# A change to a kernel

A Trainium2 kernel in Tile. Each change is traced through the code before it is run; then its result is given, and at the end why.

## The inputs

From the reference program:

~~~python
D_MODEL = 1024
BATCH = 1
SEQ = 1024
DEPTH = 2
HEAD_DIM = 64
D_MIX = D_MODEL
N_Q_HEADS = 8
N_KV_HEADS = 2
GQA_GROUP = N_Q_HEADS // N_KV_HEADS
ATTN_W = N_Q_HEADS * HEAD_DIM
KV_W = N_KV_HEADS * HEAD_DIM
N_SG_HEADS = 4
SG_W = N_SG_HEADS * HEAD_DIM
SG_CHUNK = 128
N_CONV_GROUPS = 4
CONV_W = N_CONV_GROUPS * HEAD_DIM
CONV_K = 3
D_FF = 2816
Q_BLOCK = 128
GRID_W = 64
ROPE_THETA = 10000.0
AXIS_DIM = HEAD_DIM // 2
EPS = 1e-6
PROJ_SPLITS = (ATTN_W, KV_W, KV_W, SG_W, SG_W, CONV_W, CONV_W, CONV_W)
PROJ_W = sum(PROJ_SPLITS)
kernel_name = "hybrid_parallel_heads_encoder"
_drawn_inputs = setup_inputs
def setup_inputs(seed: int = 0) -> dict:
    key = jax.random.key(seed)
    ks = jax.random.split(key, 16)
    f32 = jnp.float32
    nrm = lambda k, shape, s: jax.random.normal(k, shape, f32) * s
    res_scale = (2.0 * DEPTH) ** -0.5
    return {
        "x": jax.random.normal(ks[0], (BATCH, SEQ, D_MODEL), f32),
        "norm1_g": 1.0 + nrm(ks[1], (DEPTH, D_MODEL), 0.02),
        "w_in": nrm(ks[2], (DEPTH, D_MODEL, PROJ_W), D_MODEL ** -0.5),
        "q_norm_g": 1.0 + nrm(ks[3], (DEPTH, HEAD_DIM), 0.02),
        "k_norm_g": 1.0 + nrm(ks[4], (DEPTH, HEAD_DIM), 0.02),
        "sg_norm_g": 1.0 + nrm(ks[5], (DEPTH, SG_W), 0.02),
        "sg_w": nrm(ks[6], (DEPTH, N_SG_HEADS, SG_CHUNK, SG_CHUNK), 0.5 * SG_CHUNK ** -0.5),
        "sg_b": 1.0 + nrm(ks[7], (DEPTH, N_SG_HEADS, SG_CHUNK), 0.1),
        "conv_w": nrm(ks[8], (DEPTH, CONV_K, CONV_W), CONV_K ** -0.5),
        "w_out": nrm(ks[9], (DEPTH, D_MIX, D_MODEL), D_MIX ** -0.5 * res_scale),
        "norm2_g": 1.0 + nrm(ks[10], (DEPTH, D_MODEL), 0.02),
        "ffn_w_up": nrm(ks[11], (DEPTH, D_MODEL, 2 * D_FF), D_MODEL ** -0.5),
        "ffn_conv_w": nrm(ks[12], (DEPTH, CONV_K, 2 * D_FF), CONV_K ** -0.5),
        "ffn_w_down": nrm(ks[13], (DEPTH, D_FF, D_MODEL), D_FF ** -0.5 * res_scale),
    }
def setup_inputs(seed=0):
    import zlib
    import numpy as np
    out = dict(_drawn_inputs(seed))
    spreads = {}
    factors = {'norm1_g': 3.778,
     'q_norm_g': 32.478,
     'k_norm_g': 34.12,
     'sg_norm_g': 40.319,
     'norm2_g': 18.286,
     'sg_b': 4.008}
    for name, (base, spread) in spreads.items():
        noise = np.random.default_rng([zlib.crc32(name.encode()), seed]).standard_normal(out[name].shape)
        drawn = base * np.exp(spread * noise) if base else spread * noise
        out[name] = __import__('jax').numpy.asarray(drawn.astype(out[name].dtype))
    for name, factor in factors.items():
        out[name] = (out[name] * factor).astype(out[name].dtype)
    return out
~~~

## The kernel

This version passes the check below. Parts that the changes do not touch are left out, as marked.

~~~python
from contextlib import ExitStack
import concourse.bass as bass
import concourse.tile as tile
from concourse import mybir
from concourse._compat import with_exitstack
from concourse.masks import make_identity
F32 = mybir.dt.float32
F32R = mybir.dt.float32r
AF = mybir.ActivationFunctionType
ALU = mybir.AluOpType
AX = mybir.AxisListType
P = 128
D = 1024
NT = 1024
NB = NT // P
KC = D // P
DFF = 2816
NFF = DFF // P
EPS = 1e-6
C_K, C_SU, C_CB, C_CC, C_CX = 512, 768, 1280, 1536, 1792
FILL = (4.0, 1.5, 3.0)
TAIL = 1
LAG = 2
SLOTS = (0, 1, 3, 4)
QSLOT = 5
CHUNKS = (3, 4, 4)
DW = (
    ("E3", "E4", "E8", "W3", "E1", "E2"), ("H4", "H2"),
    ("E3", "E4", "E8", "W3", "E1", "E2", "E0", "E6"),
)
DA = ("H5", "H3")
DRING = (
    "W1", "W4", "Z0", "Z1", "G0", "G2", "G3", "W2", "W5", "G4", "G1", "G5", "E5", "E7", "E9",
    "G6", "G7", "W0",
)
D_LO = "vvp"
FREE = (0, 6)
D_LO0 = "pvpvpvpvpvpv"
D_T = "p"
D_SUM = "vvvv"
UPRING = ("E0", "E1", "E2", "E6", "E7", "E9", "G6", "G7", "E5")
GK = "W0"
assert 2 * sum(CHUNKS) == NFF
WO_RAW = ("E5", "G1", "G0", "W1")
WO_H = "aaaa"
WO_L = "vpvp"
PRE = 16.0
CW0 = ("E8", "E1", "W0")
KVLEAD = 1
SGB = 3
QT0 = KVLEAD + 7
CWE = ("p", "p")
MANUAL = {mybir.EngineType.DVE, mybir.EngineType.Pool, mybir.EngineType.Activation}
class Trunk:
    def __init__(self, ctx, tc, ins, out):
        self.tc, self.nc, self.out = tc, tc.nc, out
        self.i = ins
        nc = self.nc
        self.sb = ctx.enter_context(tc.tile_pool(name="sb", bufs=1))
        self.sm = ctx.enter_context(tc.tile_pool(name="sm", bufs=1))
        self.ps = ctx.enter_context(
            tc.tile_pool(name="ps", bufs=2, space=bass.MemoryType.PSUM)
        )
        self.n = 0
        self.ident = self.sm.tile([P, P], F32, tag="ident", name="ident")
        make_identity(nc, self.ident)
        self.identr = self.sm.tile([P, P], F32R, tag="identr", name="identr")
        nc.vector.tensor_copy(self.identr, self.ident)
        self.mhalf = self.sm.tile([P, 8], F32, tag="mhalf", name="mhalf")
        nc.gpsimd.memset(self.mhalf, -0.5)
        self.accn = 0
        self.splitn = 0
    def name(self, s):
        self.n += 1
        return f"{s}_{self.n}"
    def slot(self, tag, shape, dt=F32):
        return self.sb.tile([P] + list(shape), dt, tag=tag, name=self.name(tag))
    def S(self, tag, shape=(1024,), dt=F32):
        return self.slot(tag, shape, dt)
    def small(self, tag, shape, dt=F32, bufs=2):
        return self.sm.tile(list(shape), dt, tag=tag, bufs=bufs, name=self.name(tag))
    def big(self, dt=F32):
        return self.ps.tile([P, 1024], dt, tag="big", bufs=2, name=self.name("big"))
    def acc(self, kind=None, dt=F32):
        if kind is None:
            kind = ("pa", "po", "pa", "pf")[self.accn % 4]
            self.accn += 1
        return self.ps.tile(
            [P, 512], dt, tag=kind, bufs=2 if kind == "pa" else 1, name=self.name(kind)
        )
    def copy(self, eng, out, in_):
        nc = self.nc
        if eng == "a":
            nc.scalar.activation(out, in_, AF.Copy)
        elif eng == "v":
            nc.vector.tensor_copy(out, in_)
        else:
            nc.gpsimd.tensor_scalar(
                out=out, in0=in_, scalar1=1.0, scalar2=1.0, op0=ALU.mult, op1=ALU.mult
            )
    def split(self, h, l, src, eh, el):
        self.copy(eh, h, src)
        e = self.nc.vector if el == "v" else self.nc.gpsimd
        e.tensor_tensor(out=l, in0=src, in1=h.bitcast(F32), op=ALU.subtract)
    def rstd(self, ss, n, width=1, tag=""):
        ms = self.small("ms" + tag, [P, width], bufs=2)
        self.nc.gpsimd.tensor_scalar(
            out=ms, in0=ss, scalar1=1.0 / n, scalar2=EPS, op0=ALU.mult, op1=ALU.add
        )
        r = self.small("rs" + tag, [P, width], bufs=3)
        self.nc.gpsimd.tensor_tensor(out=r, in0=ms, in1=self.mhalf[:, 0:width], op=ALU.pow)
        return r
    def mm3(self, out, lh, ll, rh, rl, start, stop):
        mm = self.nc.tensor.matmul
        mm(out, lh, rh, start=start, stop=False)
        mm(out, lh, rl, start=False, stop=False)
        mm(out, ll, rh, start=False, stop=stop)
    def wpiece(self, src, raw, h, l, eh="p", el="p"):
        sh = list(src.shape[1:])
        w = self.S(raw, sh)
        self.nc.sync.dma_start(w, src)
        th, tl = self.S(h, sh, F32R), self.S(l, sh, F32R)
        self.split(th, tl, w, eh, el)
        return th, tl
    def consts(self, L):
        nc, i = self.nc, self.i
        raw = self.S("W4", [2, P])
        nc.gpsimd.memset(raw, 0.0)
        fw = i["ffn_conv_w"][L]
        for k in range(2):
            nc.sync.dma_start(
                raw[44 * k : 44 * k + 44, 0, :], fw[k].rearrange("(m c) -> m c", c=P)
            )
        nc.sync.dma_start(raw[0:44, 1, :], fw[2].rearrange("(m c) -> m c", c=P))
        nc.sync.dma_start(
            raw[88:94, 0, :], i["conv_w"][L].rearrange("k (j c) -> (k j) c", c=P)
        )
        nc.sync.dma_start(raw[94:98, 0, :], i["sg_b"][L])
        pt = self.acc()
        for j in range(2):
            nc.tensor.transpose(pt[:, j * P : (j + 1) * P], raw[:, j, :], self.ident)
# ... lines 142 to 148 left out
        gs = self.small("gs", [P, 384], bufs=1)
        nc.sync.dma_start(gs[:, 0:64], i["q_norm_g"][L].partition_broadcast(P))
        nc.sync.dma_start(gs[:, 64:128], i["k_norm_g"][L].partition_broadcast(P))
        nc.sync.dma_start(gs[:, 128:384], i["sg_norm_g"][L].partition_broadcast(P))
        self.gs = gs
    def fcw(self, m, k):
        if m >= NFF:
            return self.csth[:, k, m - NFF : m - NFF + 1]
        o = (0, 44, 128)[k] + m
        return self.cst[:, o : o + 1]
    def ropetabs(self):
        nc = self.nc
        cs = self.S("W4", [2, 8, 64])
        nc.sync.dma_start(cs[:, 0], self.i["cos_tab"].rearrange("(b p) c -> p b c", p=P))
        nc.sync.dma_start(cs[:, 1], self.i["sin_tab"].rearrange("(b p) c -> p b c", p=P))
        res = []
        for n, tag in ((0, "Z0"), (1, "Z1")):
# ... lines 166 to 175 left out
            gv = g.rearrange("p (x s f) -> p x s f", x=2, s=2)
            tv = t[:, 1].rearrange("p b (x s f) -> p b x s f", x=2, s=2)
            sv = cs[:, 1].rearrange("p b (x s f) -> p b x s f", x=2, s=2)
            for x in range(2):
                for s in range(2):
                    nc.vector.tensor_tensor(
                        out=tv[:, :, x, s, :],
                        in0=sv[:, :, x, s, :],
                        in1=gv[:, x, 1 - s, :].unsqueeze(1).to_broadcast([P, 8, 16]),
# ... lines 185 to 188 left out
    def load_g(self, g, tag):
        t = self.slot(tag, [D])
        self.nc.sync.dma_start(t, g.partition_broadcast(P))
        return t
    def alloc_hT(self):
        tags = [p[hl] for hl in range(2) for p in self.hreg]
        return [self.slot(t, [KC, 512], F32R) for t in tags]
    def norm_a(self, b, xt, g, tags):
        nc = self.nc
        xs = self.S(tags[b % 2])
        ss = self.small("ss", [P, 1], bufs=4)
        nc.scalar.activation(xs, xt, AF.Square, accum_out=ss)
        r = self.rstd(ss, D, tag="x")
        nc.vector.scalar_tensor_tensor(
            out=xs, in0=xt, scalar=r, in1=g, op0=ALU.mult, op1=ALU.mult
        )
        return xs
    def norm_b(self, b, xs, hT):
# ... lines 207 to 212 left out
        h, l = hT[b // 4], hT[2 + b // 4]
        s = slice((b % 4) * P, (b % 4 + 1) * P)
        pv = pt.rearrange("p (k t) -> p k t", k=KC)
        self.nc.scalar.activation(h[:, :, s], pv, AF.Copy)
        nc.vector.tensor_tensor(
            out=l[:, :, s], in0=pv, in1=h[:, :, s].bitcast(F32), op=ALU.subtract
        )
    def hblk(self, hT, b, k):
        s = slice((b % 4) * P, (b % 4 + 1) * P)
        return hT[b // 4][:, k, s], hT[2 + b // 4][:, k, s]
    def tok_mm(self, acc, hT, b, W, kper):
        for k in range(KC):
            lh, ll = self.hblk(hT, b, k)
            wh, wl = W[k // kper]
            self.mm3(acc, lh, ll, wh[:, k % kper, :], wl[:, k % kper, :], k == 0, k == KC - 1)
    def chan_mm_steps(self, acc, hT, half, W):
        wh, wl = W
        mm = self.nc.tensor.matmul
        for k in range(KC):
            h, l = hT[half][:, k, :], hT[2 + half][:, k, :]
            for j, (a, b) in enumerate(((wh, h), (wh, l), (wl, h))):
                mm(acc, a[:, k, :], b, start=k + j == 0, stop=k == KC - 1 and j == 2)
                if k < KC - 1 or j < 2:
                    yield
    def chan_mm(self, acc, hT, half, W):
        wh, wl = W
        for k in range(KC):
            self.mm3(
                acc, wh[:, k, :], wl[:, k, :], hT[half][:, k, :], hT[2 + half][:, k, :],
                k == 0, k == KC - 1,
            )
    def w_cols(self, L, c0, n):
        return self.i["w_in"][L][:, c0 : c0 + n].rearrange("(k p) c -> p k c", p=P)
    def load_wsv(self, L, js=range(4)):
        v = self.w_cols(L, C_SU, 512)
        raws = ("E8", "E9", "G6", "W0") if L == 0 else ("E8", "E9", "E8", "E9")
        for j in js:
            self.wsv[j] = self.wpiece(
                v[:, 2 * j : 2 * j + 2, :], raws[j], f"E{j}", f"E{4 + j}",
                *(("a", "v") if L == 0 and j % 2 == 0 else ("p", "p")),
            )
    def susv(self, L, b, hT):
# ... lines 255 to 271 left out
    def load_sgw(self, L):
        nc = self.nc
        ws = self.S("W4", [4, P])
        nc.sync.dma_start(ws, self.i["sg_w"][L].rearrange("h p q -> p h q"))
        pt = self.acc()
        for h in range(4):
            nc.tensor.transpose(pt[:, h * P : (h + 1) * P], ws[:, h, :], self.ident)
        t = self.S("W2", [2, 4, P], F32R)
        pv = pt.rearrange("p (h q) -> p h q", h=4)
        nc.scalar.activation(t[:, 0], pv, AF.Copy)
        nc.vector.tensor_tensor(out=t[:, 1], in0=pv, in1=t[:, 0].bitcast(F32), op=ALU.subtract)
        self.wst = t
    def sg_half(self, half):
        nc = self.nc
        for h in range(4):
            acc = self.acc()
            av = acc[:, 0:256].rearrange("p (n c) -> p n c", c=64)
            cs = slice(h * 64, h * 64 + 64)
            self.mm3(
                av, self.wst[:, 0, h, :], self.wst[:, 1, h, :],
# ... lines 292 to 298 left out
        B = self.S(("E2", "W2")[half], [2, 512])
# ... lines 300 to 308 left out
    def conv3(self, t, u, w):
        nc = self.nc
        nc.scalar.activation(t, u, AF.Copy, scale=w[1])
        nc.vector.scalar_tensor_tensor(
            out=t[:, 1:NT], in0=u[:, 0 : NT - 1], scalar=w[0], in1=t[:, 1:NT],
            op0=ALU.mult, op1=ALU.add,
        )
        nc.vector.scalar_tensor_tensor(
            out=t[:, 0 : NT - 1], in0=u[:, 1:NT], scalar=w[2], in1=t[:, 0 : NT - 1],
            op0=ALU.mult, op1=ALU.add,
        )
    def cw_load(self, L, c0, n):
        return self.wpiece(
            self.w_cols(L, c0, P), "E5" if n else CW0[0], ("G6", "G7")[n % 2] if n else CW0[1],
            ("W0", "W3")[n % 2] if n else CW0[2], *(CWE if n == 0 else ("p", "p")),
        )
    def conv_steps(self, L, hT):
        nc = self.nc
        order = [(j, c) for j in range(2) for c in (C_CC, C_CX, C_CB)]
        self.mC = [None, None]
        W = {0: self.cw_load(L, order[0][1], 0)}
        for n, (j, c) in enumerate(order):
# ... lines 331 to 337 left out
            for half in range(2):
                s = slice(half * 512, half * 512 + 512)
                pm = self.acc("pf")
                yield from self.chan_mm_steps(pm, hT, half, W[n])
                if c == C_CC:
                    nc.scalar.activation(cc[:, s], pm, AF.Copy)
                elif c == C_CX:
                    nc.vector.tensor_tensor(out=cc[:, s], in0=pm, in1=cc[:, s], op=ALU.mult)
                    if half == 1:
                        w = [self.cst[:, 88 + 2 * k + j : 89 + 2 * k + j] for k in range(3)]
                        self.conv3(t, cc, w)
                else:
                    nc.vector.tensor_tensor(out=t[:, s], in0=pm, in1=t[:, s], op=ALU.mult)
                yield
    def load_kvw(self, L):
        v = self.w_cols(L, C_K, 256)
        self.kvw = [
            self.wpiece(v[:, 4 * j : 4 * j + 4, :], ("E8", "E9")[j], ("G6", "G7")[j],
                        ("W0", "W3")[j], "a", "v")
            for j in range(2)
        ]
    def load_qw(self, L):
        v = self.w_cols(L, 0, 512)
        h, l = (self.slot(t, [KC, 512], F32R) for t in self.xreg)
        for j in range(4):
            raw = self.S(("E8", "E9")[j % 2], [2, 512])
            self.nc.sync.dma_start(raw, v[:, 2 * j : 2 * j + 2, :])
            s = slice(2 * j, 2 * j + 2)
            self.split(h[:, s], l[:, s], raw, "pa"[j % 2], "pv"[j % 2])
        self.qw = [(h, l)]
    def rope(self, dst, acc, nh, tab, b, tmp):
        nc = self.nc
        w = nh * 64
        a3 = acc[:, 0:w].rearrange("p (h c) -> p h c", c=64)
        t1 = tmp[:, 0, 0:w].rearrange("p (h c) -> p h c", c=64)
        t2 = tmp[:, 1, 0:w].rearrange("p (h c) -> p h c", c=64)
        nc.scalar.activation(t2, a3, AF.Square)
        ss = self.small("ssq", [P, 8], bufs=2)
        nc.vector.tensor_reduce(out=ss[:, 0:nh], in_=t2, op=ALU.add, axis=AX.X)
        r = self.rstd(ss[:, 0:nh], 64, nh)
        C = tab[:, 0, b, :].unsqueeze(1).to_broadcast([P, nh, 64])
        nc.vector.tensor_tensor(out=t1, in0=a3, in1=C, op=ALU.mult)
        a5 = acc[:, 0:w].rearrange("p (g s f) -> p g s f", s=2, f=16)
        t5 = tmp[:, 1, 0:w].rearrange("p (g s f) -> p g s f", s=2, f=16)
        S = tab[:, 1, b, :].rearrange("p (x s f) -> p x s f", s=2, f=16)
        for s in range(2):
# ... lines 384 to 393 left out
    def kv_block(self, b, hT):
        nc = self.nc
        if b % 4 == 0:
            for g in range(2):
                self.kT[g][b // 4] = self.S(("E9", "W1", "W4", "W5")[2 * g + b // 4], [2, 512], F32R)
            self.V[b // 4] = self.S(("E3", "E4")[b // 4], [4, 2, 2, 64], F32R)
        acc = self.acc("pa")
        self.tok_mm(acc[:, 0:256], hT, b, self.kvw, 4)
        av = acc[:, 128:256].rearrange("p (g c) -> p g c", c=64)
        V = self.V[b // 4]
        nc.scalar.activation(V[:, b % 4, :, 0, :], av, AF.Copy)
        nc.vector.tensor_tensor(
            out=V[:, b % 4, :, 1, :], in0=av, in1=V[:, b % 4, :, 0, :].bitcast(F32),
            op=ALU.subtract,
        )
        kr = self.small("kr", [P, 128], bufs=2)
        if b == 0:
            self.ktmp = self.S("E5", [4, 2, 128])
        tmp = self.ktmp[:, b % 4]
        self.rope(kr, acc, 2, self.ktab, b, tmp)
        if b == 0:
            self.kcat = self.S("E0", [2, 2, 2, 2, 64], F32R)
        kc = self.kcat[:, b % 2]
        k3 = kr.rearrange("p (g c) -> p g c", c=64)
# ... lines 418 to 428 left out
    def q_block(self, b, hT):
        if b % 2 == 0:
            self.q[b // 2] = self.S(f"G{2 + b // 2}", [2, 512])
        acc = self.big()[:, 0:512]
        self.tok_mm(acc, hT, b, self.qw, 8)
        tmp = self.S(f"E{6 + b % 2}", [2, 512])
        self.rope(self.q[b // 2][:, b % 2, :], acc, 8, self.qtab, b, tmp)
    def q_transpose(self, b):
        nc = self.nc
# ... lines 438 to 445 left out
        for e in range(2):
# ... lines 447 to 449 left out
            nc.vector.tensor_tensor(
                out=qT[64:128, :, e, :], in0=src, in1=h.bitcast(F32), op=ALU.subtract
            )
        self.qT = qT.rearrange("p j e t -> p (j e) t")
    def ring(self):
        self.phn += 1
        return f"E{6 + self.phn % 3}"
    def att_scores(self, u, r, pu):
        nc = self.nc
        g = u % 2
        S = self.big()
# ... lines 461 to 475 left out
    def att_T(self, kc, pu):
# ... lines 477 to 484 left out
        nc.vector.tensor_tensor(
            out=hl[:, 1, :], in0=pt, in1=hl[:, 0, :].bitcast(F32), op=ALU.subtract
        )
        return hl
    def att_PV(self, u, kc, O, hl):
        v = self.V[kc // 4][:, kc % 4, u % 2].rearrange("p l c -> p (l c)")
        self.nc.tensor.matmul(O, v, hl[:, 0, :], start=kc == 0, stop=False)
        self.nc.tensor.matmul(O, v, hl[:, 1, :], start=False, stop=kc == 7)
    def att_out(self, u, O):
# ... lines 494 to 496 left out
        if b % 4 == 0:
            self.mA[th][g] = self.S((("E0", "E1"), ("G2", "G3"))[th][g], [2, 512])
        Ov = O.rearrange("p (j e t) -> p j e t", j=2, e=2)
        tmp = self.small("ot", [P, 2, P], bufs=2)
        s = slice((b % 4) * P, (b % 4 + 1) * P)
        A = self.mA[th][g]
        nc.scalar.activation(tmp[0:64], Ov[64:128, :, 0, :], AF.Copy)
        nc.scalar.activation(tmp[64:128], Ov[0:64, :, 1, :], AF.Copy)
        nc.vector.tensor_tensor(out=A[0:64, :, s], in0=Ov[0:64, :, 0, :], in1=tmp[0:64], op=ALU.add)
        nc.vector.tensor_tensor(
            out=A[64:128, :, s], in0=Ov[64:128, :, 1, :], in1=tmp[64:128], op=ALU.add
        )
    def attention(self, filler):
        NU = 2 * NB
        due = PRE
        prev = None
        left = []
        for u in range(NU + 2):
            if u < NU:
                pu = self.slot(self.xreg[u % 2], [4, 1024])
            O, hls = None, []
            for kc in range(8):
                if u == 0:
                    while due >= 1:
                        next(filler, None)
                        due -= 1
                if 0 < u <= NU:
                    hls.append(self.att_T(kc, prev))
                if u < NU and kc in SLOTS:
                    self.att_scores(u, SLOTS.index(kc), pu)
                if u % 2 == 1 and u < NU - 1 and kc == QSLOT:
                    self.q_transpose(u // 2 + 1)
                if u <= NU:
                    due += FILL[0] if u == 0 else FILL[2] if u == NU else FILL[1]
                while due >= 1:
                    next(filler, None)
                    due -= 1
                if left:
                    self.att_PV(*left.pop(0))
                    if not left:
                        self.att_out(u - 2, O0)
                if 0 < u <= NU and kc >= LAG:
                    O = O or self.acc("po")
                    self.att_PV(u - 1, kc - LAG, O, hls[kc - LAG])
            if 0 < u <= NU:
# ... lines 542 to 544 left out
                O0 = O
                if not left:
                    self.att_out(u - 1, O)
            prev = pu
    def load_wo0(self, L):
        v = self.i["w_out"][L][:, 0:512].rearrange("(k p) c -> p k c", p=P)
        T = [self.slot(t, [2, 4, 512], F32R) for t in self.xreg]
        raws = []
        for j in range(4):
            raw = self.S(WO_RAW[j], [2, 512])
            k = (4, 6, 0, 2)[j]
            self.nc.sync.dma_start(raw, v[:, k : k + 2, :])
            raws.append(raw)
        for j in range(4):
            t, s = T[j // 2], slice(2 * (j % 2), 2 * (j % 2) + 2)
            self.split(t[:, 0, s, :], t[:, 1, s, :], raws[j], WO_H[j], WO_L[j])
        self.wo0 = [(t[:, 0], t[:, 1]) for t in (T[1], T[0])]
    def load_wo1(self, L):
        v = self.i["w_out"][L][:, 512:1024].rearrange("(k p) c -> p k c", p=P)
        raws = []
        for j in range(4):
            raw = self.S(("E5", "E8", "E3", "E4")[j], [2, 512])
            self.nc.sync.dma_start(raw, v[:, 2 * j : 2 * j + 2, :])
            raws.append(raw)
        self.wo1 = []
        for j in range(4):
            th = self.S(("E9", "W1", "W4", "W5")[j], [2, 512], F32R)
            tl = self.S(("G4", "G0", "E6", "E7")[j], [2, 512], F32R)
            self.split(th, tl, raws[j], "pa"[j % 2], "pv"[j % 2])
            self.wo1.append((th, tl))
    def out_proj(self, b, half):
        nc = self.nc
        th = b // 4
        s = slice((b % 4) * P, (b % 4 + 1) * P)
        t = slice(b * P, (b + 1) * P)
        n = b % 2
        mh = self.S(("G6", "G7")[n], [8, P], F32R)
        ml = self.S(("W0", "W3")[n], [8, P], F32R)
        srcs = [
            (slice(4, 6), self.mB[th][:, :, s]), (6, self.mC[0][:, t]), (7, self.mC[1][:, t]),
            (slice(0, 2), self.mA[th][0][:, :, s]), (slice(2, 4), self.mA[th][1][:, :, s]),
        ]
        for k, src in srcs:
            self.split(mh[:, k, :], ml[:, k, :], src, "a", "p")
        acc = self.acc()
        W, kper = (self.wo0, 4) if half == 0 else (self.wo1, 2)
        for n, k in enumerate([4, 5, 6, 7, 0, 1, 2, 3]):
            wh, wl = W[k // kper]
# ... lines 593 to 597 left out
    def norm2_alloc(self):
        self.raw = [self.slot(t, [KC, 512]) for t in self.hreg[0]]
        self.A = {n: self.slot(t, [2, 4, 512], F32R) for n, t in zip(("11", "12"), self.xreg)}
    def norm2_b(self, b, xs):
# ... lines 602 to 607 left out
        pv = pt.rearrange("p (k t) -> p k t", k=KC)
        s = slice((b % 4) * P, (b % 4 + 1) * P)
        r0, r1 = self.raw
        if b == 4:
            self.A["22"] = self.slot(self.xo[0], [2, 4, 512], F32R)
        if b < 4:
            nc.scalar.activation(r0[:, :, s], pv, AF.Copy)
        for n, k in (("11", 0), ("12", 4)) if b < 4 else (("22", 4),):
            h, l = self.A[n][:, 0, :, s], self.A[n][:, 1, :, s]
            self.split(h, l, pv[:, k : k + 4, :], "a", "v")
        if b >= 4:
            a11, a12, s3, s2 = r0[:, 0:4, s], r0[:, 4:8, s], r1[:, 0:4, s], r1[:, 4:8, s]
            nc.vector.tensor_tensor(out=s3, in0=a11, in1=pv[:, 0:4, :], op=ALU.subtract)
            nc.vector.tensor_tensor(out=s2, in0=pv[:, 4:8, :], in1=s3, op=ALU.subtract)
            nc.gpsimd.tensor_tensor(out=a11, in0=s2, in1=a11, op=ALU.add)
            nc.gpsimd.tensor_tensor(out=a12, in0=a12, in1=s2, op=ALU.subtract)
    def norm2_end(self, names):
        r0, r1 = self.raw
# ... lines 626 to 630 left out
        ):
            if n not in names:
                continue
            if isinstance(where, str):
                t = self.A[n] = self.slot(where, [2, 4, 512], F32R)
                for k in (0, 2):
                    self.split(t[:, 0, k : k + 2], t[:, 1, k : k + 2], src[:, k : k + 2], "a", els[k // 2])
            else:
                t = self.A[n] = [self.S(w, [2, 512], F32R) for w in where]
                for k in range(2):
                    self.split(t[k], t[2 + k], src[:, 2 * k : 2 * k + 2], "a", els[k])
    def norm2_step(self, b, xs, g, xout):
        self.out_proj(b, 1)
        self.nc.sync.dma_start(xout[b], self.x[b])
        if b >= 1:
            xs[b - 1] = self.norm_a(b - 1, self.x[b - 1], g, ("G1", "G5"))
        if b >= 2:
            self.norm2_b(b - 2, xs[b - 2])
    def a_op(self, n, k):
        t = self.A[n]
        if isinstance(t, list):
            return t[k // 2][:, k % 2, :], t[2 + k // 2][:, k % 2, :]
        return t[:, 0, k, :], t[:, 1, k, :]
    def up_load(self, L, f, which=(0, 1)):
        raws = []
        for j in which:
            m = f + j * NFF
            v = self.i["ffn_w_up"][L][:, m * P : (m + 1) * P].rearrange("(k p) c -> p k c", p=P)
            w = self.S(("E3", "E4", "E8", "W3")[(2 * f + j) % 4], [KC, P])
            self.nc.sync.dma_start(w, v)
            raws += [w[:, 0:4], w[:, 4:8]]
        return raws
    def up_split(self, src, el="p"):
        t = self.S(UPRING[self.wun % len(UPRING)], [2, 4, P], F32R)
        self.wun += 1
        self.split(t[:, 0], t[:, 1], src, "a", el)
        return t
    def up_prep(self, f, raws, steps=("11", "T1", "T2", "21", "T3", "22", "T4")):
        b11, b21, b12, b22 = raws
        B = self.B.setdefault(f, {})
        of = {"11": b11, "T1": b11, "T2": b11, "21": b21, "T3": b12, "22": b22, "T4": b21}
        subs = {"T1": (b12, b11), "T2": (b22, b11), "T3": (b22, b12), "T4": (b21, b11)}
        for n in steps:
            t = n.upper()
            if t in subs and t not in self.formed.setdefault(f, set()):
                p, q = subs[t]
                self.formed[f].add(t)
                self.nc.gpsimd.tensor_tensor(out=of[t], in0=p, in1=q, op=ALU.subtract)
            if n == t:
                early = f < 2 and n in ("11", "21")
                B[n] = self.up_split(of[n], "v" if early or n in ("11", "T2", "T3") else "p")
    def block_mm(self, out, a, B, first, last):
        mm = self.nc.tensor.matmul
        for k in range(4):
            h, l = self.a_op(a, k)
            wh, wl = B[:, 0, k, :], B[:, 1, k, :]
            for j, (w, x) in enumerate(((wh, h), (wh, l), (wl, h))):
                mm(
                    out, w, x, start=first and k + j == 0, stop=k == 3 and j == 2,
                    skip_group_check=True,
                )
    def up_ahead(self, f, B):
        u, c2 = self.acc("pa"), self.acc(("po", "pf")[f])
        self.block_mm(u, "11", B["11"], True, False)
        self.block_mm(c2, "12", B["21"], True, True)
        return u, c2
    def up_ahead_copy(self, f, u, c2):
        if f == 0:
            self.p1 = self.S(GK)
        p1 = self.p1[:, f * 512 : f * 512 + 512]
        self.nc.scalar.activation(p1, u, AF.Copy)
        return u, c2, p1
    def up_tile(self, f, B, ahead=None, L=None):
        nc = self.nc
        if f < 2:
            self.tmp[f] = self.slot(self.hreg[0][1 - f], [4, 1024])
        tmp = self.tmp[f % 2]
        ug, uv, tg, tv = (tmp[:, n, :] for n in range(4))
        lo, hi = slice(0, 512), slice(512, 1024)
        p1, p5, u1 = tg[:, lo], tg[:, hi], tv[:, lo]
        add = lambda out, ps, sb: nc.vector.tensor_tensor(out=out, in0=ps, in1=sb, op=ALU.add)
        cp = lambda out, ps: nc.scalar.activation(out, ps, AF.Copy)
        if ahead:
            u, c2, p1 = ahead
            c5 = self.big()[:, lo] if f == 0 else self.acc("po")
        else:
            u, c2, c5 = (self.acc(t) for t in ("pa", "po", "pf"))
            self.block_mm(u, "11", B["11"], True, False)
            cp(p1, u)
        if not ahead:
            self.block_mm(c5, "S1", B["T1"], True, False)
            cp(p5, c5)
        self.block_mm(u, "S2", B["T2"], False, False)
        cp(u1, u)
        if ahead:
            self.block_mm(c5, "S1", B["T1"], True, False)
            cp(p5, c5)
        if not ahead:
            self.block_mm(c2, "12", B["21"], True, True)
        add(ug[:, lo], c2, p1)
        self.block_mm(u, "S3", B["T3"], False, False)
        add(uv[:, hi], u, p5)
        scales = lambda j: [self.fcw(j, k) for k in range(3)]
        if L is not None:
            self.order = ExitStack()
            self.order.enter_context(self.tc.manual_schedule(engines=MANUAL))
            self.down_begin(L)
        self.block_mm(c5, "S4", B["22"], False, True)
        add(uv[:, lo], c5, u1)
        self.block_mm(u, "22", B["T4"], False, True)
        if L is None:
            cp(ug[:, hi], u)
        cg, cv = self.big(), self.big()
        self.conv3(cv, uv, scales(NFF + f))
        if L is not None:
            self.down_ops(0, 1, (0,))
            cp(ug[:, hi], u)
        self.conv3(cg, ug, scales(f))
        if L is not None:
            self.down_ops(0, 1, (1,))
            nc.scalar.activation(uv, cv, AF.Copy)
            cv = uv
            self.down_ops(0, 1, (2,))
        nc.scalar.activation(ug, cg, AF.Tanh, scale=0.5)
        nc.vector.scalar_tensor_tensor(
            out=tg, in0=ug, scalar=1.0, in1=cg, op0=ALU.add, op1=ALU.mult
        )
        if f % 2 == 0:
            self.gk = tv if f == 0 else self.S(GK)
            nc.vector.tensor_tensor(out=self.gk, in0=cv, in1=tg, op=ALU.mult)
            nc.sync.dma_start(self.gdram[f // 2][:, 0, :], self.gk[:, lo])
            return
        nc.vector.tensor_tensor(out=tv, in0=cv, in1=tg, op=ALU.mult)
        a11, a21, a12, a22 = self.gk[:, lo], self.gk[:, hi], tv[:, lo], tv[:, hi]
        s1, s2, s3, s4 = (tmp[:, n // 2, (n % 2) * 512 : (n % 2) * 512 + 512] for n in range(4))
        for e, o, p, q, op in (
            (0, s3, a11, a21, ALU.subtract), (1, s1, a21, a22, ALU.add),
            (2, s2, s1, a11, ALU.subtract), (3, s4, a12, s2, ALU.subtract),
        ):
            self.vp("p" if L is not None else D_SUM[e]).tensor_tensor(out=o, in0=p, in1=q, op=op)
        g = self.gdram[f // 2]
        for q, row in (((1, 6), tv), ((2, 3), tmp[:, 0, :]), ((5, 4), tmp[:, 1, :])):
            row = row.rearrange("p (a c) -> p a c", a=2)
            if q[0] > q[1]:
                for n in range(2):
                    nc.sync.dma_start(g[:, q[n], :], row[:, n])
            else:
                nc.sync.dma_start(g[:, q[0] : q[1] + 1 : q[1] - q[0], :], row)
    def vp(self, e):
        return self.nc.vector if e == "v" else self.nc.gpsimd
    def down_w(self, L, c):
        W = []
        for tag in DW[c]:
            if tag[0] == "H":
                t = self.slot(tag, [4, D])
                W += [t[:, n, :] for n in range(4)]
            else:
                W.append(self.S(tag))
        for n, w in enumerate(W):
            f = 2 * sum(CHUNKS[:c]) + n
            self.nc.sync.dma_start(w, self.i["ffn_w_down"][L][f * P : (f + 1) * P, :])
        lo, hi = slice(0, 512), slice(512, 1024)
        self.dW[c] = [
            (W[2 * n][:, lo], W[2 * n][:, hi], W[2 * n + 1][:, lo], W[2 * n + 1][:, hi])
            for n in range(len(W) // 2)
        ]
    def down_split(self, src):
        t = self.S(DRING[self.drn % len(DRING)], [2, 512], F32R)
        e = D_LO0[self.drn] if self.drn < len(D_LO0) else D_LO[self.drn % len(D_LO)]
        self.drn += 1
        self.split(t[:, 0], t[:, 1], src, "a", e)
        return t
    def down_ops(self, c, m, pairs=None):
        sub = lambda o, p, q: self.vp(D_T).tensor_tensor(out=o, in0=p, in1=q, op=ALU.subtract)
        ops, i0 = self.dops.setdefault((c, m), []), sum(CHUNKS[:c])
        G = self.dG.setdefault(c, {})
        for n in pairs or range(CHUNKS[c]):
            b11, b12, b21, b22 = self.dW[c][n]
            if m % 2 == 0:
                w = min(2, 7 - m)
                G[n] = self.ga[self.dan // 4 % 2][:, self.dan % 4]
                self.dan += 1
                self.nc.sync.dma_start(G[n][:, 0:w], self.gdram[i0 + n][:, m : m + w, :])
            if m == 2:
                sub(b11, b12, b11)
            elif m == 3:
                sub(b11, b22, b11)
            elif m == 5:
                sub(b12, b22, b12)
            elif m == 6:
                sub(b21, b21, b11)
            a = self.down_split(G[n][:, m % 2])
            ops.append((a, self.down_split((b11, b21, b11, b11, b22, b12, b21)[m])))
    def down_begin(self, L):
        self.drn = self.dan = 0
        self.ga = [self.slot(t, [4, 2, 512]) for t in DA]
        self.dops = {}
        self.down_ops(0, 0)
        self.alloc_x(self.xreg)
        xout = self.out[0].rearrange("(b p) d -> b p d", p=P)
        for b in range(NB):
            self.load_x(b, xout)
    def down_step(self, c, m, store):
        nc = self.nc
        x0, x1 = self.xt
        lo, hi = slice(0, 512), slice(512, 1024)
        x11, x12, x21, x22 = x0[:, :, lo], x0[:, :, hi], x1[:, :, lo], x1[:, :, hi]
        d = (x11, x11, x22, x12, x12, x22, x21)[m]
        if m == 0:
            self.dU = [self.acc(k) for k in ("pa", "po", "pa", "pf")]
        elif m == 2:
            self.dV = [self.big() for _ in range(2)]
        ops = self.dops.pop((c, m))
        for h in range(2):
            if m in (0, 3, 5, 6):
                banks = self.dU[2 * h : 2 * h + 2]
                parts = [(banks[j], 2 * h + j) for j in range(2)]
            else:
                bg = self.big() if m == 1 else self.dV[h]
                banks = [bg[:, lo], bg[:, hi]]
                parts = [(bg.rearrange("p (j c) -> p j c", j=2), slice(2 * h, 2 * h + 2))]
            order = [(n, j) for j in range(2) for n in range(len(ops))]
            if c == 0 and m < 2:
                order.sort()
            for n, j in order:
                o, s = banks[j], slice((2 * h + j) * P, (2 * h + j + 1) * P)
                a, b = ops[n]
                ah, al = a[:, 0, s], a[:, 1, s]
                for q, (p, r) in enumerate(((ah, b[:, 0]), (ah, b[:, 1]), (al, b[:, 0]))):
                    nc.tensor.matmul(
                        o, p, r, start=n + q == 0 and m < 3,
                        stop=n == len(ops) - 1 and q == 2, skip_group_check=True,
                    )
            for src, b in parts:
                nc.vector.tensor_tensor(out=d[:, b], in0=src, in1=d[:, b], op=ALU.add)
            if c + 1 == len(CHUNKS) and store is not None and m in (4, 6):
                for b in (2 * h, 2 * h + 1):
                    b += 2 * (m - 4)
                    nc.sync.dma_start(store[b], self.x[b])
    def down(self, L, store):
        steps = [(c, m) for c in range(len(CHUNKS)) for m in range(7)]
        for n, (c, m) in enumerate(steps):
            if n + 1 < len(steps) and steps[n + 1] not in self.dops:
                self.down_ops(*steps[n + 1])
            if m == 2 and c + 1 < len(CHUNKS):
                self.down_w(L, c + 1)
            self.down_step(c, m, store)
            if (c, m) == FREE:
                self.order.close()
    def alloc_x(self, tags):
        t = [self.slot(tag, [4, D]) for tag in tags]
        self.xt = t
        self.x = [t[b // 4][:, b % 4, :] for b in range(NB)]
    def load_x(self, b, src):
        self.nc.sync.dma_start(self.x[b], src[b])
    def run(self, depth):
        nc, i = self.nc, self.i
        xin = i["x"][0].rearrange("(b p) d -> b p d", p=P)
        xout = self.out[0].rearrange("(b p) d -> b p d", p=P)
        gdram = self.tc.dram_tile([NFF // 2, P, 7, 512], F32, name="gdram")
        self.gdram = [gdram[n] for n in range(NFF // 2)]
        self.xreg, self.hreg = ("H0", "H1"), [("H2", "H3"), ("H4", "H5")]
        for L in range(depth):
            if L == 0:
                self.alloc_x(self.xreg)
            hT = self.alloc_hT()
            self.su, self.vnh, self.vnl = [0, 0], [0, 0], [0, 0]
            self.mB, self.mA = [0, 0], [[0, 0], [0, 0]]
            self.kT, self.V, self.q = [[0, 0], [0, 0]], [0, 0], [0] * 4
            self.phn = self.wun = 0
            self.wsv = [None] * 4
            if L > 0:
                g1 = self.load_g(i["norm1_g"][L], "W1")
                self.load_wsv(L)
                self.consts(L)
            xs = [None] * NB
            for b in range(NB + 2):
                if b < NB:
                    if L == 0:
                        self.load_x(b, xin)
                        if b == 0:
                            g1 = self.load_g(i["norm1_g"][L], "W1")
                            self.load_wsv(L, (0, 1))
                        elif b == 1:
                            self.load_wsv(L, (2, 3))
                            self.consts(L)
                    xs[b] = self.norm_a(b, self.x[b], g1, ("Z0", "Z1"))
                if 0 <= b - 1 < NB:
                    self.norm_b(b - 1, xs[b - 1], hT)
                if 0 <= b - 2 < NB:
                    self.susv(L, b - 2, hT)
            self.load_kvw(L)
            self.load_sgw(L)
            self.load_qw(L)
            self.ropetabs()
            if L > 0:
                for b in range(NB):
                    nc.sync.dma_start(xout[b], self.x[b])
            self.sg_half(0)
            for n in range(NB + KVLEAD):
                if n < NB:
                    self.kv_block(n, hT)
                if n == SGB:
                    self.sg_half(1)
                if n >= KVLEAD:
                    self.q_block(n - KVLEAD, hT)
                if n == QT0:
                    self.q_transpose(0)
            filler = self.conv_steps(L, hT)
            with self.tc.manual_schedule(engines={mybir.EngineType.PE}):
                self.attention(filler)
                for _ in filler:
                    pass
            self.load_wo0(L)
            self.xo = self.hreg[1]
            self.alloc_x(self.xo)
            for b in range(NB):
                self.load_x(b, xin if L == 0 else xout)
            self.load_wo1(L)
            for b in range(NB):
                self.out_proj(b, 0)
            g2 = self.load_g(i["norm2_g"][L], "E5")
            self.norm2_alloc()
            ahead, raws, self.tmp = [], {}, [None, None]
            self.B, self.formed = {}, {}
            for b in range(NB):
                self.norm2_step(b, xs, g2, xout)
                if b == 2:
                    raws[0], raws[1] = self.up_load(L, 0), self.up_load(L, 1, (0,))
                elif b == 4:
                    self.up_prep(0, raws[0], ("11", "21", "T1", "t2", "t3", "t4"))
            raws[1] += self.up_load(L, 1, (1,))
            with self.tc.manual_schedule(engines=MANUAL):
                xs[7] = self.norm_a(7, self.x[7], g2, ("G1", "G5"))
                ahead.append(self.up_ahead(0, self.B[0]))
                self.up_prep(1, raws[1], ("11", "21"))
                self.norm2_b(6, xs[6])
                ahead[0] = self.up_ahead_copy(0, *ahead[0])
                self.up_prep(0, raws[0], ("T2",))
                self.norm2_b(7, xs[7])
                self.up_prep(0, raws[0], ("T3",))
                ahead.append(self.up_ahead(1, self.B[1]))
                ahead[1] = self.up_ahead_copy(1, *ahead[1])
                self.norm2_end(("S2", "S1", "S3"))
                self.up_prep(0, raws[0], ("22",))
# ... lines 976 to 980 left out
            for f in range(NFF):
                if f > 0 and f + 1 < NFF:
                    raws[f + 1] = self.up_load(L, f + 1)
                    self.up_prep(f + 1, raws.pop(f + 1))
                if f + 1 == NFF:
                    self.dW, self.dG = {}, {}
                    self.down_w(L, 0)
                self.up_tile(
                    f, self.B.pop(f), ahead[f] if f < 2 else None, L if f + 1 == NFF else None
                )
            self.down(L, xout if L == depth - 1 else None)
@with_exitstack
def trunk(ctx: ExitStack, tc: tile.TileContext, ins, out, depth):
    Trunk(ctx, tc, ins, out).run(depth)
_INS = [
# ... lines 996 to 998 left out
_OUTS = [((1, 1024, 1024), "float32")]
def _rope_tables():
    import numpy as np
    f = np.float32
    inv = (f(1.0) / np.power(f(10000.0), np.arange(16, dtype=f) * f(2) / f(32))).astype(f)
    t = np.arange(NT)
    cos, sin = [], []
    for pos in (t // 64, t % 64):
        a = (pos.astype(f)[:, None] * inv[None, :]).astype(np.float64)
        c, s = np.cos(a).astype(f), np.sin(a).astype(f)
        cos += [c, c]
        sin += [-s, s]
    return np.concatenate(cos, 1), np.concatenate(sin, 1)
def kernel(**inputs):
# ... lines 1013 to 1021 left out
    for name, a in data.items():
        arrays[f"in_{name}_dram"] = a
        aps[name] = nc.dram_tensor(
            f"in_{name}_dram", a.shape, _mybir.dt.from_np(a.dtype), kind="ExternalInput"
        ).ap()
    out = nc.dram_tensor(
# ... lines 1028 to 1034 left out
~~~

## The check

Each version is built for the chip and then run in the instruction-level simulator with its race detector on. The run must end, and the outputs must be finite and agree with the reference within bounds. A version can fail by a data race, a semaphore race, a deadlock, NaN or inf, wrong values, a read of memory that it has not written, or a refusal by the build. The simulator fills memory that was never written with NaN and refuses most reads of bytes that still belong to an earlier tile. Tile gives a tile its slot at its first write; tiles of one tag take their slots in the order in which the code first writes them, while other ready work may be reordered; a deadlock over slots is found when the kernel is built. The race detector takes semaphore waits and drains, with what follows from them, as order. Queue order serves between TensorE's matmuls and transposes, except in the row-tile case below; on another engine it does not order a compute instruction's write after an earlier compute instruction's read, whatever the distance. It also counts as data races, when nothing orders them, two engines on one PSUM bank and 32-partition quadrant, reads included; two matmuls from different row tiles of one tiling mode into one bank and quadrant; and two Pool instructions in which different Q7 cores both read or both write the same 16 partitions, the cores being counted from each operand's start partition. A wait on an engine's compute instruction covers its earlier compute instructions. Most reads of SBUF or PSUM bytes last written under another tensor's name are refused, padding included.

## Change 1, to the kernel above

~~~diff
--- before.py
+++ after.py
@@ -26,18 +26,20 @@
 CHUNKS = (3, 4, 4)
 DW = (
     ("E3", "E4", "E8", "W3", "E1", "E2"), ("H4", "H2"),
-    ("E3", "E4", "E8", "W3", "E1", "E2", "E0", "E6"),
+    ("E3", "E4", "E8", "W3", "E1", "E2", "E0", "W0"),
 )
 DA = ("H5", "H3")
 DRING = (
     "W1", "W4", "Z0", "Z1", "G0", "G2", "G3", "W2", "W5", "G4", "G1", "G5", "E5", "E7", "E9",
-    "G6", "G7", "W0",
+    "G6", "G7", "E6",
 )
 D_LO = "vvp"
 FREE = (0, 6)
 D_LO0 = "pvpvpvpvpvpv"
 D_T = "p"
 D_SUM = "vvvv"
+D_SUM0 = "pppp"
+LATE = (0, 2)
 UPRING = ("E0", "E1", "E2", "E6", "E7", "E9", "G6", "G7", "E5")
 GK = "W0"
 assert 2 * sum(CHUNKS) == NFF
@@ -761,13 +763,22 @@
             nc.sync.dma_start(self.gdram[f // 2][:, 0, :], self.gk[:, lo])
             return
         nc.vector.tensor_tensor(out=tv, in0=cv, in1=tg, op=ALU.mult)
+        if L is None:
+            self.up_sums(f, tmp, D_SUM)
+        else:
+            self.down_ops(0, 2)
+            self.last_sums = lambda: self.up_sums(f, tmp, D_SUM0)
+    def up_sums(self, f, tmp, engines):
+        nc = self.nc
+        lo, hi = slice(0, 512), slice(512, 1024)
+        tv = tmp[:, 3, :]
         a11, a21, a12, a22 = self.gk[:, lo], self.gk[:, hi], tv[:, lo], tv[:, hi]
         s1, s2, s3, s4 = (tmp[:, n // 2, (n % 2) * 512 : (n % 2) * 512 + 512] for n in range(4))
         for e, o, p, q, op in (
             (0, s3, a11, a21, ALU.subtract), (1, s1, a21, a22, ALU.add),
             (2, s2, s1, a11, ALU.subtract), (3, s4, a12, s2, ALU.subtract),
         ):
-            self.vp("p" if L is not None else D_SUM[e]).tensor_tensor(out=o, in0=p, in1=q, op=op)
+            self.vp(engines[e]).tensor_tensor(out=o, in0=p, in1=q, op=op)
         g = self.gdram[f // 2]
         for q, row in (((1, 6), tv), ((2, 3), tmp[:, 0, :]), ((5, 4), tmp[:, 1, :])):
             row = row.rearrange("p (a c) -> p a c", a=2)
@@ -800,18 +811,18 @@
         self.drn += 1
         self.split(t[:, 0], t[:, 1], src, "a", e)
         return t
+    def down_load(self, c, m):
+        i0, w = sum(CHUNKS[:c]), min(2, 7 - m)
+        for n in range(CHUNKS[c]):
+            g = self.dG[c, n, m // 2] = self.ga[self.dan // 4 % 2][:, self.dan % 4]
+            self.dan += 1
+            self.nc.sync.dma_start(g[:, 0:w], self.gdram[i0 + n][:, m : m + w, :])
     def down_ops(self, c, m, pairs=None):
         sub = lambda o, p, q: self.vp(D_T).tensor_tensor(out=o, in0=p, in1=q, op=ALU.subtract)
-        ops, i0 = self.dops.setdefault((c, m), []), sum(CHUNKS[:c])
-        G = self.dG.setdefault(c, {})
+        ops = self.dops.setdefault((c, m), [])
         for n in pairs or range(CHUNKS[c]):
             b11, b12, b21, b22 = self.dW[c][n]
-            if m % 2 == 0:
-                w = min(2, 7 - m)
-                G[n] = self.ga[self.dan // 4 % 2][:, self.dan % 4]
-                self.dan += 1
-                self.nc.sync.dma_start(G[n][:, 0:w], self.gdram[i0 + n][:, m : m + w, :])
-            if m == 2:
+            if m == 2 and c > 0:
                 sub(b11, b12, b11)
             elif m == 3:
                 sub(b11, b22, b11)
@@ -819,13 +830,17 @@
                 sub(b12, b22, b12)
             elif m == 6:
                 sub(b21, b21, b11)
-            a = self.down_split(G[n][:, m % 2])
+            a = self.down_split(self.dG[c, n, m // 2][:, m % 2])
             ops.append((a, self.down_split((b11, b21, b11, b11, b22, b12, b21)[m])))
     def down_begin(self, L):
         self.drn = self.dan = 0
         self.ga = [self.slot(t, [4, 2, 512]) for t in DA]
         self.dops = {}
+        self.down_load(0, 0)
+        self.down_load(0, 2)
         self.down_ops(0, 0)
+        for b11, b12, _, _ in self.dW[0]:
+            self.vp(D_T).tensor_tensor(out=b11, in0=b12, in1=b11, op=ALU.subtract)
         self.alloc_x(self.xreg)
         xout = self.out[0].rearrange("(b p) d -> b p d", p=P)
         for b in range(NB):
@@ -871,7 +886,11 @@
         steps = [(c, m) for c in range(len(CHUNKS)) for m in range(7)]
         for n, (c, m) in enumerate(steps):
             if n + 1 < len(steps) and steps[n + 1] not in self.dops:
+                if steps[n + 1][1] % 2 == 0:
+                    self.down_load(*steps[n + 1])
                 self.down_ops(*steps[n + 1])
+            if (c, m) == LATE:
+                self.last_sums()
             if m == 2 and c + 1 < len(CHUNKS):
                 self.down_w(L, c + 1)
             self.down_step(c, m, store)
~~~

### Trace

1. The diff, in order.
- `DW[2]` ends in `"W0"` instead of `"E6"`; `DRING[17]` becomes `"E6"` instead of `"W0"`.
- `D_SUM0 = "pppp"` and `LATE = (0, 2)` are new.
- The end of `up_tile` moves into `up_sums`. The last tile instead emits `down_ops(0, 2)` and stores a closure.
- `down_load` takes the gdram loads out of `down_ops`; `dG` is keyed `(c, n, m // 2)`.
- The m = 2 subtraction for c = 0 moves to `down_begin`, which also loads rows 2 and 3.
- `down` calls `down_load` before even steps and `last_sums` at (0, 2).

2. Ring tags. Does `"E6"` in `DRING` meet a live tile? `down_ops(0, 0)`, `(0, 1)` and `(0, 2)` take drn 0-5, 6-11 and 12-17. The last six are E5, E7, E9, G6, G7, E6. NFF is 22, so the last tile is f = 21. With seven splits per f, B[21] starts at wun 147, and 147 % 9 = 3, giving E6 (11), E7 (T1), E9 (T2), G6 (21), G7 (T3), E5 (22), E0 (T4). All seven `block_mm` calls of `up_tile` stand before the new `self.down_ops(0, 2)`, so every older tile in these slots has its last reader earlier in the code. The ring wait can be met. E6 holds [2, 512] F32R, 4096 bytes per partition, like its UPRING tile [2, 4, 128].

3. `DW[2]`. It is E3, E4, E8, W3, E1, E2, E0, W0. None of these is in the new `DRING`, so a weight that lives through seven steps is not in the ring. W0 as `self.S("W0")` is 4096 bytes, the size of `self.S(GK)`. No space growth follows.

4. Lifetime of gk. At f = 20 `self.gk = self.S(GK)` sits in W0, and it is now read at (0, 2). Before that call drn reaches 24, because `down_ops(0, 3)` is emitted first: indices 18-23 wrap to W1, W4, Z0, Z1, G0, G2. W0 is absent from the ring. The next W0 tile comes from `down_w(L, 2)` at (1, 2), later in code. This is what the tag swap is for, and gk survives.

5. Lifetime of tmp. `self.tmp[1]` is `hreg[0][0]` = H2. The late sums read `tmp[:, 3, :]` and write `tmp[:, 0:2]`. DW[1] is H4 and H2, taken by `down_w(L, c + 1)` at m == 2, the same iteration as LATE. The printed order is `self.last_sums()` first, then `down_w`. The H2 weight tile therefore waits on the sums and their stores; reversed, it would have been a stale read. The `tv` product and the `cv = uv` read precede the closure, so overwriting ug and uv is harmless.

6. Does the closure compute the same thing? s1..s4 and the operands are unchanged; `tv = tmp[:, 3, :]` matches the tuple `ug, uv, tg, tv`. For f = 1, gk is the old tmp[0] tv, used at once. Even f returns earlier. L is given only for f = 21, which is odd. Engine strings have four letters for e = 0..3. Pool operands are all SBUF.

7. DRAM order. The late sums store rows 1-6 of gdram[10]. Chunk 0 reads pairs 0-2, chunk 1 pairs 3-6, and chunk 2 pairs 7-10, first at `down_load(2, 0)` in step (1, 6). The write at (0, 2) is before it in code, so the read is recorded as its dependent. The early `down_load(0, 2)` reads rows 2:4 of pairs 0-2, whose `(2, 3)` stores were emitted at f = 1, 3 and 5.

8. ga slots. Early loads: (0, 0) takes dan 0, 1, 2 = ga[0][0..2]; (0, 2) takes 3, 4, 5 = ga[0][3], ga[1][0], ga[1][1]. These are disjoint, so row 1 for `down_ops(0, 1)` is intact. (0, 4) takes 6, 7, 8 = ga[1][2], ga[1][3], ga[0][0]; the readers of ga[0][0], steps 0 and 1, are already emitted. (0, 6) takes 9-11. Chunk 1 starts at 12, four per load, alternating ga[1] and ga[0]; a load overwrites only a group whose ops are emitted. The last load, (2, 6), has w = 1 and reads `[:, 0]`. ga[1] is H3, now written in `down_begin`; its older tile is tmp[0] of f = 20, and f = 20 has no sums, so its readers are all behind.

9. Keys. m = 3 reads `dG[c, n, 1][:, 1]`, loaded at m = 2; m = 5 reads key 2, column 1; m = 6 key 3, column 0. `down` skips (0, 1) and (0, 2) because both are in `dops` and not yet popped, so nothing is loaded or split twice. dG is reset before the last `up_tile` of each layer.

10. The early subtraction. Does any consumer between it and m = 2 still want the old b11? `down_ops(0, 0)` splits b11 first. `down_ops(0, 1)` uses b21, in the other tile of the pair. m = 2 then uses b11 = b12 - b11, guarded by `m == 2 and c > 0` against repetition; m = 3 forms b22 - b11 from it. The values agree with the older sequence. The Pool write after ACT and Vector reads of b11 is an ordinary tracked dependency. All 128 partitions start at 0, so each Q7 core keeps its own 16.

11. Can the manual order deadlock? DVE, Pool and ACT keep code order up to (0, 6); PE does not have to. `down_ops(0, 2)` on ACT follows the tanh and the `cp` of u, so it holds up no PSUM evacuation needed by B[21]'s matmuls. Its slots wait only on matmuls whose PSUM tiles c5 and u are read earlier on ACT and DVE. `down_ops(0, 3)` needs the slots of (0, 0); those matmuls need pa, po, pf tiles whose readers are also earlier. Step (0, 1) needs two bigs, released once cg and cv are read, before `down_ops(0, 2)`. The Pool sums wait on tv and gk alone. No backward edge appears.

12. Hidden lines. Where `norm2_end` puts the S tiles is partly left out. The six newly advanced splits use only tags that B[21] held, so that placement does not bear on them; the splits of steps 0 and 1 keep their place in code. H5, the other ga tag, also keeps its first write in `down_begin`.

13. Engine letters. The low-part engine depends on drn, and the call order 0, 1, 2, 3 is unchanged, so each split keeps its engine. F32R tiles are still written by the same copy and subtract pair, legal as before. PSUM use in `down_step` is untouched.

14. Weighing. No fault was found. The riskiest new access is the late read of gk in W0 and tmp in H2, during the ring's second lap. For gk it is closed by `"E6"` replacing `"W0"` in `DRING`, and H2 is not in `DRING`. What remains is a slot cycle in the manual region that the printed lines do not show. The forecast is that the version passes.

Verdict before the run: it passes the check (chance of passing: 90 in 100).

### Result

The version passed the check.

## Why change 1 passed

A near version deadlocked:

~~~text
DeadlockException: Deadlock detected!
Tile H2_1347_8193 (needed by I-8198, InstDMACopy from kernel.py::802) is waiting for a slot of tag 'H2' of pool 'sb' (bufs=1); all of that tag's slots are held by H2_1021_5159.
Tile E4_1407_8688 (needed by I-8696, InstDMACopy from kernel.py::802) is waiting for a slot of tag 'E4' of pool 'sb' (bufs=1); all of that tag's slots are held by E4_1302_7885.
Tile E3_1406_8687 (needed by I-8695, InstDMACopy from kernel.py::802) is waiting for a slot of tag 'E3' of pool 'sb' (bufs=1); all of that tag's slots are held by E3_1301_7884.
[cut]
~~~

From that version to this one:

~~~diff
--- before.py
+++ after.py
@@ -27,10 +27,10 @@
 DW = (
     ("E3", "E4", "E8", "W3", "E1", "E2"), ("H4", "H2"),
-    ("E3", "E4", "E8", "W3", "E1", "E2", "E0", "E6"),
+    ("E3", "E4", "E8", "W3", "E1", "E2", "E0", "W0"),
 )
 DA = ("H5", "H3")
 DRING = (
     "W1", "W4", "Z0", "Z1", "G0", "G2", "G3", "W2", "W5", "G4", "G1", "G5", "E5", "E7", "E9",
-    "G6", "G7", "W0",
+    "G6", "G7", "E6",
 )
 D_LO = "vvp"
~~~

The easiest place to break was the ring: the last tile now emits `self.down_ops(0, 2)`, ring indices 12 to 17, before `self.last_sums()`. The sums still read `self.gk`, which `GK = "W0"` keeps in W0. Index 17 of `DRING` is now `"E6"`, whose older B[21] tile was last read by matmuls earlier in code, so its wait can be met.

The near version had `"W0"` at index 17. The new W0 tile had to wait for gk's release, which needs the Pool sums. That split's low part is also on Pool (`D_LO[17 % 3]` is `"p"`), and the manual order puts it before the sums, which closes a cycle.

The message agrees: H2_1347 (likely the H2 weights of `down_w`) waits on H2_1021, likely `self.tmp[1]`, which the stuck sums read and write. E3_1406 and E4_1407, likely chunk 2 weights, wait behind likely chunk 0 tiles. No W0 line is printed, as the message is cut.

The deciding rule is that a slot is released only after all accessors, joined with the manual order of `MANUAL`. The first half is Tile's rule, the second is in the code. `DW[2]` takes W0 only later, after the sums.

On a chip. No chip run of this version is shown, and a pass in the simulator leaves that open.

The trace in hindsight. Steps 2 and 4 decided it: E6 is free by index 17, and gk's W0 is out of the ring.

Step 5, "it would have been a stale read", is false: a slot is released only after all its accessors, so the weight tile would wait for the sums (not run).

Step 11, "wait on tv and gk alone", is false: in Pool's manual order the sums also stand behind the Pool low splits at indices 14, 17, 20 and 23 and the m = 3 subtractions. The link at index 17 made the near version's cycle. The same step's "only on matmuls whose PSUM tiles c5 and u" leaves out c2: index 15 takes G6, which B[21]["21"] held, and its matmuls write c2. That tile is also read earlier, by the add into `ug[:, lo]`, so the conclusion stands.

Step 12 rightly set the left-out `norm2_end` lines aside, since the six advanced splits use only tags that B[21] held. The pass settles step 14's doubt about a hidden slot cycle.

To carry over. When reads of a tile are moved later under a manual engine order, list each ring index emitted in between and check that none takes that tile's tag, above all where the ring's split and the delayed readers share an engine.
